# A change to a kernel

A Trainium2 kernel in raw Bass. Each change is traced through the code before it is run; then its result is given, and at the end why.

## The inputs

From the reference program:

~~~python
D_MODEL = 1024
BATCH = 1
SEQ = 512
DEPTH = 1
CHUNK = 64
EPS = 1e-6
A_HEADS = 8
A_KV_HEADS = 2
A_HEAD_DIM = 64
A_GROUP = A_HEADS // A_KV_HEADS
A_WINDOW = 128
A_WINDOW_CHUNKS = A_WINDOW // CHUNK
REL_BUCKETS = 32
REL_MAX_DIST = 128
B_HEADS = 4
B_KEY_DIM = 128
B_VAL_DIM = 128
B_CONV = 4
B_CONV_CH = 2 * B_HEADS * B_KEY_DIM + B_HEADS * B_VAL_DIM
MEM_LEN = 256
X_HEADS = 4
X_HEAD_DIM = 128
N_GROUPS = 4
EXPERTS_PER_GROUP = 8
N_EXPERTS = N_GROUPS * EXPERTS_PER_GROUP
TOP_K_IN_GROUP = 2
D_EXPERT = 256
IN_SIZES = (A_HEADS * A_HEAD_DIM, A_KV_HEADS * A_HEAD_DIM, A_KV_HEADS * A_HEAD_DIM,
            B_HEADS * B_KEY_DIM, B_HEADS * B_KEY_DIM, B_HEADS * B_VAL_DIM, B_HEADS * B_VAL_DIM,
            B_HEADS, B_HEADS, D_MODEL, D_MODEL)
IN_COLS = sum(IN_SIZES)
kernel_name = "hybrid_swa_gdn_hmoe_block"
~~~

The reference program's inputs, by name, type and shape:

~~~text
x: float32 [1, 512, 1024]
mem: float32 [1, 256, 1024]
rel_bias_table: float32 [32, 8]
norm_mix_g: float32 [1, 1024]
w_in: float32 [1, 1024, 4872]
a_sink: float32 [1, 8]
b_conv_w: float32 [1, 4, 1536]
b_A_log: float32 [1, 4]
b_dt_bias: float32 [1, 4]
b_norm_g: float32 [1, 128]
w_up_a: float32 [1, 512, 1024]
w_up_b: float32 [1, 512, 1024]
w_out: float32 [1, 1024, 1024]
norm_x_g: float32 [1, 1024]
norm_mem_g: float32 [1, 1024]
w_cq: float32 [1, 1024, 512]
w_ck: float32 [1, 1024, 512]
w_cv: float32 [1, 1024, 512]
w_co: float32 [1, 512, 1024]
norm_ffn_g: float32 [1, 1024]
w_group_router: float32 [1, 1024, 4]
b_group_router: float32 [1, 4]
w_expert_router: float32 [1, 1024, 32]
b_expert_router: float32 [1, 32]
w_exp_gate: float32 [1, 32, 1024, 256]
w_exp_up: float32 [1, 32, 1024, 256]
w_exp_down: float32 [1, 32, 256, 1024]
norm_final_g: float32 [1024]
~~~

## The kernel

This version passes the check below. Parts that the changes do not touch are left out, as marked.

~~~python
from contextlib import ExitStack
import numpy as np
# ... lines 3 to 8 stand in the diff
AX = mybir.AxisListType.X
P = 128
T = 512
NT = T // P
D = 1024
KD = D // P
EPS = 1e-6
A_HEADS, A_DIM, WIN = 8, 64, 64
A_KEYS = 3 * WIN
BIAS_W = 192
B_HEADS = 4
X_HEADS = 4
MEM = 256
NM = MEM // P
BUCKETS = 32
EXPERTS, GROUPS, PER_GROUP, FE = 32, 4, 8, 256
CAP = 64
ROUNDS = T // CAP
ROUND_SLOTS = CAP * EXPERTS
SLOTS = T * EXPERTS
PAD_TOKEN = 1 << 20
LEVELS = [1, 2, 4, 8, 16, 32, 64]
BANKS = 8
# ... lines 32 to 38 stand in the diff
BIG = 1e30
C_AQ, C_AK, C_BQ, C_BZ, C_AB, C_GA, C_GB = 0, 512, 768, 2304, 2816, 2824, 3848
K_ID, K_INCL, K_STRICT, K_ONES, K_M1T, K_LEVEL = 0, 1, 2, 3, 4, 5
# ... lines 42 to 73 left out
def job_order():
    jobs = [("vec",)] + [("hT", "mix", t, q) for t in range(NT) for q in range(2)]
    jobs += [("conv", 0)]
    for i in range(1, 12):
        if i == 4:
            jobs.append(("bias",))
        jobs.append(("conv", i))
# ... lines 81 to 87 stand in the diff
            out += [(kind, a), (kind, b)]
        for n in range(1, len(LEVELS)):
            out += [("P", a, n), ("P", b, n)]
# ... lines 91 to 107 left out
    for k, job in enumerate(delta):
        jobs.append(job)
        while n < len(other) and n * len(delta) < (k + 1) * len(other):
            jobs.append(other[n])
            n += 1
# ... lines 113 to 119 stand in the diff
    jobs += [("cq", h) for h in range(X_HEADS)]
    jobs += [job for stage, t in [("xs", 0), ("xs", 1), ("xp", 0), ("xs", 2), ("xv", 0), ("xp", 1), ("xs", 3), ("xv", 1),
                                  ("xp", 2), ("co", 0), ("xv", 2), ("xp", 3), ("co", 1), ("xv", 3), ("co", 2)]
             for job in ([(stage, t)] if stage == "xv" else [(stage, t, 0), (stage, t, 1)])]
    ffn = [[("hT", "ffn", t, q) for q in range(2)] for t in range(NT)]
    jobs += ffn[0] + [("rt", 0), ("co", 3, 0)] + ffn[1] + [("co", 3, 1), ("rt", 1)] + ffn[2] + [("rt", 2)]
# ... lines 126 to 132 stand in the diff
    k = job[0]
    if k == "conv":
        return [("w_in", C_BQ + 256 * (job[1] // 2))]
    if k == "z":
        return [("w_in", C_BZ + 256 * job[1])]
    if k == "aq":
        return [("w_in", C_AQ), ("w_in", C_AQ + 256)]
    if k in ("ak", "av"):
        return [("w_in", C_AK)]
    if k == "ga":
        return [("w_in", C_GA + 256 * (job[1] // 2))]
    if k == "gb":
        return [("w_in", C_GB + 256 * (job[1] // 2))]
    if k in ("ua", "ub"):
        return [(k, 512 * (job[1] // 4))]
    if k == "wo":
        return [("wo", 256 * job[1])]
    if k == "ck":
        return [("ck", 256 * job[1])]
    if k == "cv":
        return [("cv", 0), ("cv", 256)]
    if k == "cq":
        return [("cq", 256 * (job[1] // 2))]
    if k == "co":
        return [("co", 512 * job[2])]
    return []
def program(nc, x, mem, rel_bias_table, norm_mix_g, w_in, a_sink, b_conv_w, b_A_log, b_dt_bias, b_norm_g,
# ... lines 160 to 162 left out
    jobs = job_order()
    at = {job: n for n, job in enumerate(jobs)}
    nth = {}
    for who in ("act", "dve"):
        for n, job in enumerate(j for j in jobs if emptied_by(j) == who):
            nth[job] = n + 1
    softmax_at = {jobs[at[("pt", t, 0)] - SOFTMAX_LEAD]: t for t in range(NT)}
    norm_at = {jobs[at[("ty", c)] - NORM_LEAD]: c for c in (0, 2)}
    chunks, last_use = [], {}
    for job in jobs:
        for c in chunks_of(job):
            if c not in last_use:
# ... lines 175 to 180 stand in the diff
    y_rows = nc.dram_tensor("y_rows", (ROUND_SLOTS, D), F32, kind="Internal").ap()
    y_more = nc.dram_tensor("y_more", (SLOTS - ROUND_SLOTS, D), F32, kind="Internal").ap()
    with ExitStack() as ctx:
        def sb(name, shape, dt=F32):
            return ctx.enter_context(nc.sbuf_tensor(name, shape, dt))
        def sem(name):
            return ctx.enter_context(nc.semaphore(name))
        bank = ctx.enter_context(nc.psum_tensor("bank", [P, BANKS, 512], F32))
        xres = sb("xres", [P, NT, D])
        hT = sb("hT", [P, KD, T])
        mT = hT
        rows = sb("rows", [P, 2, D])
        ring = sb("ring", [P, RING, CHUNK_W])
        cst = sb("cst", [P, K_ALL])
        ids = sb("ids", [P, NT], I32)
# ... lines 196 to 202 stand in the diff
                a = buf[:, top[0]:top[0] + words]
                top[0] += words
                assert top[0] <= limit, top[0]
                return a.rearrange(pattern, **kw) if pattern else a
            return cut
        cut = cutter(arena, arena_words)
# ... lines 209 to 211 left out
        zs = cut(NT * T, "p (i h d) -> p i h d", i=NT, h=B_HEADS)
        aqT = cut(4 * T, "p (i t) -> p i t", i=4)
        yaT = aqT
# ... lines 215 to 221 stand in the diff
        work = {}
        for name in ("e", "x", "a", "at", "xt", "bgk", "kd", "bv", "aqk", "w"):
            work[name] = cut(2 * T, "p (b h l) -> p b h l", b=2, h=B_HEADS)
        work["p"] = work["e"]
        u_sb = cut(T, "p (h l) -> p h l", h=B_HEADS)
# ... lines 227 to 243 stand in the diff
        gated = rt[:, 0:P]
        hid = gated
        gate_th = gated
        hidT = rt[:, P:2 * P]
        ysb = rows[:, :, :].rearrange("p t (b n) -> p (t b) n", n=512)[:, 0:DEEP]
        cut = cutter(tiny, 768)
# ... lines 250 to 256 left out
        squares, var, rstd, newton = cut(20), cut(32), cut(32), cut(32)
# ... lines 258 to 262 left out
        cut = cutter(rt, 1280)
# ... lines 264 to 270 left out
        before = cut(160, "p (t e) -> p t e", t=NT + 1)
# ... lines 272 to 288 left out
        first_in = sem("first_in")
        small_in = sem("small_in")
# ... lines 291 to 296 stand in the diff
        rstd_ready = sem("rstd_ready")
        rows_ready = sem("rows_ready")
# ... lines 299 to 320 left out
        merged_ready = sem("merged_ready")
# ... lines 322 to 325 left out
        pad_out, listed, idx_in = sem("pad_out"), sem("listed"), sem("idx_in")
        xg_clear = sem("xg_clear")
        w_loaded = [sem(f"w_loaded{b}") for b in range(UNROLL)]
        idx_set, gathering, turning, loading = sem("idx_set"), sem("gathering"), sem("turning"), sem("loading")
        gathered = [sem(f"gathered{b}") for b in range(UNROLL)]
# ... lines 331 to 342 left out
        def steps(eng, own):
# ... lines 344 to 350 left out
            def after(ins, s=own):
                ins.then_inc(s, 1)
                eng.wait_ge(s, count(s))
            def tell(s):
                eng.sem_inc(s, 1)
                count(s)
            return after, mark, tell, counted
        def job_done(eng, job):
            eng.wait_ge(done, at[job] + 1)
        def job_empty(eng, job):
# ... lines 361 to 366 stand in the diff
            _, n, tp = job
            return zs[:, 2 * tp:2 * tp + 2, 2 * n:2 * n + 2, :].rearrange("p t h d -> p t (h d)")
        def scores_of(t):
            n = A_KEYS if t else P
# ... lines 371 to 374 left out
        HALF = P // 2
# ... lines 376 to 379 left out
        first = [
# ... lines 381 to 403 left out
        def chunk_source(c, lo):
            kind, c0 = c
# ... lines 406 to 410 left out
        def expert_parts(b):
            w = arena[:, b * EW:(b + 1) * EW] if b < UNROLL - 1 else ring[:, :, :].rearrange("p r w -> p (r w)")
            return [w[:, 0:KD * FE].rearrange("p (k f) -> p k f", k=KD),
                    w[:, KD * FE:2 * KD * FE].rearrange("p (k f) -> p k f", k=KD),
                    w[:, 2 * KD * FE:EW].rearrange("p (k n) -> p k n", k=2)]
        def expert_sources(e):
            pick = bass.ds(e, 1) if not isinstance(e, int) else slice(e, e + 1)
            return [w_exp_gate[0, pick].rearrange("o (p k) f -> (o p) k f", k=KD),
                    w_exp_up[0, pick].rearrange("o (p k) f -> (o p) k f", k=KD),
                    w_exp_down[0, pick].rearrange("o (k p) n -> (o p) k n", p=P)]
        @block.sync
# ... lines 422 to 431 stand in the diff
                if n == RING - 1:
# ... lines 433 to 476 stand in the diff
                parts, sources = expert_parts(b), expert_sources(i * UNROLL + b)
                sp.wait_ge(w_loaded[(b - 2) % UNROLL], i * 48 + (48 if b >= 2 else 0))
                sp.sem_inc(loading, 1)
                sp.wait_ge(gu_done, i * UNROLL + (b + 1 - UNROLL))
                for n in range(2):
                    sp.dma_start(parts[n], sources[n]).then_inc(w_loaded[b], 16)
                sp.wait_ge(down_done, i * UNROLL + (b + 1 - UNROLL))
                sp.dma_start(parts[2], sources[2]).then_inc(w_loaded[b], 16)
# ... lines 485 to 490 left out
            with sp.If(most > CAP):
                sp.wait_ge(down_done, EXPERTS)
                for r, e, n in rounds(sp):
                    sp.wait_ge(more_down, n + 1)
                    sp.dma_start(idx_all[0:CAP, :], slot_token.rearrange("(s e) o -> s (e o)", e=EXPERTS)[bass.ds(r * CAP, CAP), :]).then_inc(more_idx_in, 16)
                    for part, src in zip(expert_parts(UNROLL - 1), expert_sources(e)):
                        sp.dma_start(part, src).then_inc(more_w, 16)
            for t in range(NT):
                sp.wait_ge(fin_ready, t + 1)
                sp.dma_start(out[0, t * P:(t + 1) * P, :], xres[:, t, :]).then_inc(out_done, 16)
            sp.wait_ge(out_done, 16 * NT)
# ... lines 502 to 512 stand in the diff
                    for ch in (norm_at[job], norm_at[job] + 1):
                        o_c = o_sb[:, ch % 2]
# ... lines 515 to 546 left out
            pool.wait_ge(pad_out, 16)
# ... lines 548 to 557 left out
            def gather(i, count):
                for b in range(count):
                    if not isinstance(i, int) or i * UNROLL + b >= DEEP:
                        pool.wait_ge(turned, i * UNROLL + (b + 1 - DEEP))
                    col = idx_all[0:CAP, i * UNROLL + b:i * UNROLL + b + 1] if isinstance(i, int) else idx_all[0:CAP, bass.ds(i * UNROLL + b, 1)]
                    pool.tensor_copy(idx[b][0:CAP, :], col).then_inc(idx_set, 1)
                    pool.wait_ge(idx_set, i * UNROLL + b + 1)
# ... lines 565 to 572 left out
            def pick(table, slots, bound, sems):
                for t in range(NT):
                    for j in range(2):
                        pool.indirect_dma_start(out=arena[:, (2 * t + j) * D:(2 * t + j + 1) * D], out_offset=None, in_=table,
                                                in_offset=bass.IndirectOffsetOnAxis(ap=slots[j][:, t:t + 1], axis=0),
                                                bounds_check=bound, oob_is_err=False).then_inc(sems[2 * t + j], 16)
# ... lines 579 to 596 left out
        def _(pe):
            def chunk_here(c):
                pe.wait_ge(chunk_in[place[c] % RING], 32 * (place[c] // RING + 1))
            def sums(o, pairs):
# ... lines 601 to 613 stand in the diff
                    return pe.transpose(o[:, 0:n], vec_rows[0:n, :], ident[0:n, 0:n])
                if k == "bias":
                    return sums(o[0:A_HEADS, 0:BIAS_W], [(table[0:BUCKETS, :], cst[0:BUCKETS, K_BUCKET:K_BUCKET + BIAS_W])])
                if k == "hT":
                    _, phase, t, q = job
                    if phase == "ffn":
                        pe.wait_ge(hrow_ready, t + 1)
                    else:
                        pe.wait_ge(rows_ready, NORM_TILES[phase] + t + 1)
# ... lines 623 to 636 stand in the diff
                        pe.wait_ge(small_in, SMALL)
                    pe.wait_ge(sq_ready, i + 1)
                    for t in range(NT):
                        ins = sums(o[:, t:t + 1], [(conv_sq[:, i % 2, t * P:(t + 1) * P], const(K_ONES)[:, 0:1])])
                    return ins
                if k == "ab":
                    for t in range(NT):
                        ins = sums(o[:, 8 * t:8 * t + 8], [(hT[:, kk, t * P:(t + 1) * P], w_ab[:, kk, :]) for kk in range(KD)])
                    return ins
# ... lines 646 to 652 stand in the diff
                    sums(o[:, 0:16], [(const(K_INCL), g_tok)])
                    return sums(o[:, 16:32], [(const(K_ONES), g_tok)])
                if k == "aq":
                    j = job[1]
                    for kk in range(KD):
                        for v, c in enumerate(chunks_of(job)):
                            ins = pe.matmul(o[HALF * v:HALF * v + HALF, :], wide(c)[:, kk, 64 * j:64 * j + 64], hT[:, kk, :],
                                            start=(kk == 0), stop=(kk == KD - 1))
# ... lines 661 to 667 stand in the diff
                    if t == 0 and g == 0:
                        for need in (("aq", 3), ("ak",)):
                            job_empty(pe, need)
                    v, n = g // 2, A_KEYS if t else P
                    first = t * P - WIN if t else 0
# ... lines 673 to 688 left out
                if k == "pv":
# ... lines 690 to 692 left out
                    for v in range(2):
                        pairs = [(av[:, t, HALF * v:HALF * v + HALF], pt_own[:, 4 * v:4 * v + 4, :])]
# ... lines 695 to 698 left out
                if k in ("G", "kk", "qk", "tA", "tk", "tAT", "tv", "w", "u", "o1", "o2", "S", "ty", "P", "XP", "PX"):
# ... lines 700 to 708 left out
                    for s, v in waits.get(k, []):
# ... lines 710 to 724 left out
                    for h in range(B_HEADS):
                        pairs = {
# ... lines 727 to 738 left out
                        turn = {"tA": lambda: w["x"][:, h], "tAT": lambda: w["a"][:, h], "tk": lambda: qkv[:, 4 + h, tok],
                                "tv": lambda: qkv[:, 8 + h, tok], "ty": lambda: zs[:, c, h]}
                        if k in turn:
                            ins = pe.transpose(oh4[:, h], turn[k](), ident)
                        else:
# ... lines 744 to 761 stand in the diff
                    for i in range(2):
                        ins = sums(o[:, MEM * i:MEM * i + MEM], [(wide(chunks_of(job)[0])[:, kk, P * i:P * i + P], memT[:, kk, :]) for kk in range(KD)])
                    return ins
                if k == "cv":
                    m = job[1]
                    for i, c in enumerate(chunks_of(job)):
                        ins = sums(o[:, 256 * i:256 * i + 256], [(memT[:, kk, m * P:(m + 1) * P], wide(c)[:, kk, :]) for kk in range(KD)])
# ... lines 769 to 776 stand in the diff
                    for i in range(2):
                        h = 2 * hp + i
                        ins = sums(o[:, MEM * i:MEM * i + MEM], [(cqT[:, h, t * P:(t + 1) * P], ckT[:, h, :])])
                    return ins
                if k == "xp":
                    _, t, hp = job
# ... lines 783 to 787 left out
                if k == "xv":
                    t = job[1]
                    job_empty(pe, ("xp", t, 1))
                    for h in range(X_HEADS):
                        ins = sums(oh4[:, h], [(cv[:, m, h * P:(h + 1) * P], probT[t % 2][:, h, m, :]) for m in range(NM)])
                    return ins
# ... lines 794 to 800 stand in the diff
                    return sums(o[:, 0:36], [(hT[:, kk, t * P:(t + 1) * P], w_rt[:, kk, :]) for kk in range(KD)])
                if k == "pos":
# ... lines 803 to 815 left out
            def turn(b, s):
                pe.sem_inc(turning, 1)
                for kk in range(KD):
                    src = xg[:, b % DEEP, :].rearrange("p (d k) -> p k d", k=KD)[:, kk, :]
# ... lines 820 to 840 left out
            def expert(i, b, turn_next):
                e1 = i * UNROLL + b + 1
                pe.wait_ge(w_loaded[b], 48 * i + 48)
# ... lines 844 to 873 left out
        def _(act):
            after, _, _, _ = steps(act, step["act"])
            def copy(o, i, s, scale=1.0):
# ... lines 877 to 899 stand in the diff
                e = emptied["act"]
                if k == "o2":
# ... lines 902 to 907 left out
                if k == "bias":
                    act.wait_ge(biasf_ready, 1)
                    act.dma_start(bias_rows, bias_f[0:A_HEADS, :].rearrange("p (o c) -> p o c", o=1).to_broadcast([A_HEADS, WIN, BIAS_W])).then_inc(bias_out, 16)
                    act.wait_ge(bias_out, 16)
                    act.wait_ge(bias_clear, 1)
                    for lo in (0, WIN):
                        src = bass.AP(tensor=bias_rows.tensor, offset=bias_rows.offset + WIN - 1,
                                      ap=[[BIAS_W - 1, WIN], [WIN * BIAS_W, A_HEADS], [1, 2 * WIN]])
                        act.dma_start(bias[lo:lo + WIN, :, lo:lo + 2 * WIN], src).then_inc(bias_in, 16)
# ... lines 917 to 970 left out
                if k == "tAT":
                    copy(work["at"][:, c % 2], oh4, e)
                if k == "w":
                    copy(work["w"][:, c % 2], oh4, e, scale=-1.0)
                if k == "u":
# ... lines 976 to 981 stand in the diff
                    norm_rows("mem", NM, lambda t: rows[:, t, :])
                if k == "ck":
                    copy(ckT[:, 2 * c:2 * c + 2, :], o.rearrange("p (h m) -> p h m", h=2), e)
                if k == "cv":
                    copy(cv[:, c, :], o, e)
                if k == "wo" and job[1:] == (3, 1):
                    act.wait_ge(res_ready, 1)
                    job_done(act, ("hT", "mem", NM - 1, 1))
                    norm_rows("x", NT, lambda t: xres[:, t, :])
                if k == "cq":
                    copy(cqT[:, c, :], o, e)
                if k == "xs":
                    _, t, hp = job
# ... lines 995 to 1002 stand in the diff
                                                   scale=float(P) ** -0.5, accum_out=stat[:, 8 + h:9 + h])
                        after(ins, e if i else step["act"])
                if k == "xp":
                    if job[1] >= 2 and c == 0:
# ... lines 1007 to 1019 stand in the diff
                if k == "rt" and c == NT - 1:
                    act.wait_ge(grp_ready, 1)
# ... lines 1022 to 1027 left out
            def act_experts(i, count):
                for b in range(count):
# ... lines 1030 to 1033 left out
                    act.wait_ge(y_out[y], i * (32 * UNROLL // DEEP) + 32 * (b // DEEP) + 32)
                    nc.scalar.activation(ysb[:, y, :], bank[:, 4 + b % 2, :], ACT.Copy).then_inc(y_sb, 1)
                    act.wait_ge(y_sb, e1 + 2)
                    for half in range(2):
                        dst = y_rows.rearrange("(s e) n -> s e n", e=EXPERTS)[0:CAP, bass.ds(i * UNROLL + b, 1), 512 * half:512 * half + 512]
                        act.dma_start(dst.rearrange("s o n -> s (o n)"), ysb[CAP * half:CAP * half + CAP, y, :]).then_inc(y_out[y], 16)
# ... lines 1040 to 1045 left out
            with act.If(most > CAP):
# ... lines 1047 to 1050 left out
                for r, e, n in rounds(act):
# ... lines 1052 to 1057 left out
                    for half in range(2):
                        dst = y_more.rearrange("(s e) n -> s e n", e=EXPERTS)[bass.ds(r * CAP - CAP, CAP), bass.ds(e, 1), 512 * half:512 * half + 512]
                        act.dma_start(dst.rearrange("s o n -> s (o n)"), ysb[CAP * half:CAP * half + CAP, 0, :]).then_inc(more_out, 16)
# ... lines 1061 to 1066 left out
        def _(dve):
# ... lines 1068 to 1078 left out
            def rms(base, n, s=None):
                dve.wait_ge(squared, base + n)
# ... lines 1081 to 1084 left out
            def tap(i, s):
                n = 3 * KD + 12 * (3 - s) + i
                return cols[:, n:n + 1]
# ... lines 1088 to 1093 stand in the diff
                mine = emptied_by(job) == "dve"
                if job in norm_at:
                    ch = norm_at[job]
                    job_empty(dve, ("o2", ch + 1))
# ... lines 1098 to 1112 left out
                if k == "bias":
                    after(nc.vector.tensor_copy(bias_f[0:A_HEADS, :], o[0:A_HEADS, 0:BIAS_W]), biasf_ready)
                    tell(e)
                if k == "hT" and mine:
# ... lines 1117 to 1122 stand in the diff
                    for s in range(1, 4):
                        ins = stt(out=y[:, s:T], in0=o[:, 0:T - s], scalar=tap(c, s), in1=y[:, s:T], op0=ALU.mult, op1=ALU.add)
                        if s < 3:
# ... lines 1126 to 1194 left out
                if k in ("kk", "qk"):
                    b, dst, dec = c % 2, *(("x", "a") if k == "kk" else ("aqk", "e"))
                    dve.wait_ge(dec_ready, 2 * c + (1 if k == "kk" else 2))
# ... lines 1198 to 1238 left out
                if k in ("ua", "ub"):
                    job_empty(dve, ("g" + k[1], c))
                    g = (gate_a if k == "ua" else gate_b)[:, c, :]
                    if k == "ua" and c == 0:
                        job_done(dve, ("gb", 7))
                    if k == "ua":
                        after(stt(out=mT[:, c, :], in0=g, scalar=1.0, in1=o, op0=ALU.add, op1=ALU.mult), e)
                    else:
# ... lines 1247 to 1252 stand in the diff
                    after(stt(out=xs, in0=o.rearrange("p (t c) -> p t c", t=2), scalar=0.5, in1=xs, op0=ALU.mult, op1=ALU.add), e)
                    if (q, tp) == (3, 1):
# ... lines 1255 to 1260 stand in the diff
                    _, t, hp = job
                    job_done(dve, job)
                    nm = stat[:, 4 + 2 * hp:6 + 2 * hp]
# ... lines 1264 to 1270 left out
                if k == "co":
                    _, t, n = job
                    xs = xres[:, t, 512 * n:512 * n + 512]
# ... lines 1274 to 1281 left out
                            job_done(dve, ("hT", "ffn", tile - 2, 1))
# ... lines 1283 to 1331 left out
            def dve_experts(i, count):
                for b in range(count):
                    e1 = i * UNROLL + b + 1
                    dve.wait_ge(turned, e1)
                    nc.vector.tensor_copy(xgT[:, b % 2, :, :], bank[:, 0, :].rearrange("p (k s) -> p k s", k=KD)).then_inc(turned_sb, 1)
# ... lines 1337 to 1347 left out
            with dve.If(most > CAP):
                for r, e, n in rounds(dve):
                    dve.wait_ge(more_turned, n + 1)
                    nc.vector.tensor_copy(xgT[:, 0, :, :], bank[:, 0, :].rearrange("p (k s) -> p k s", k=KD)).then_inc(more_turned_sb, 1)
# ... lines 1352 to 1391 left out
~~~

## The check

Each version is built for the chip and then run in the instruction-level simulator with its race detector on. The run must end, and the outputs must be finite and agree with the reference within bounds. A version can fail by a data race, a semaphore race, a deadlock, NaN or inf, wrong values, a read of memory that it has not written, or a refusal by the build. The simulator fills memory that was never written with NaN and refuses most reads of bytes that still belong to an earlier tile.

## Change 1, to the kernel above

~~~diff
--- before.py
+++ after.py
@@ -3,6 +3,7 @@
 import concourse.bass as bass
 from concourse import mybir
 F32 = mybir.dt.float32
+F32R = mybir.dt.float32r
 I32 = mybir.dt.int32
 ALU = mybir.AluOpType
 ACT = mybir.ActivationFunctionType
@@ -32,7 +33,6 @@
 RING = 3
 CHUNK_W = 2048
 UNROLL = 6
-EARLY = 4
 EW = 2 * KD * FE + 2 * D
 TURNS, REST = divmod(EXPERTS, UNROLL)
 DEEP = 3
@@ -81,7 +81,7 @@
         if i >= 3 and i - 3 < 8:
             jobs.append(("ss", i - 3))
     jobs += [("ab",), ("z", 0, 0), ("gcum",), ("z", 0, 1), ("z", 1, 0), ("z", 1, 1)]
-    jobs += [("aq", j) for j in range(4)] + [("ak",), ("av",)]
+    jobs += [("ak",), ("av",)] + [("aq", j) for j in range(4)]
     def chunk_pair(a, b):
         out = []
         for kind in ("G", "kk", "qk", "tA", "tk", "tAT", "tv"):
@@ -113,7 +113,7 @@
     jobs += [("gb", f) for f in range(3)] + [("ty", 2), ("ty", 3)] + [("gb", f) for f in range(3, 8)]
     jobs += [("hT", "mem", t, q) for t in range(NM) for q in range(2)]
     jobs += [("ck", 0), ("ck", 1)]
-    jobs += [(k, f) for f in range(8) for k in ("ua", "ub")]
+    jobs += [(k, f) for k in ("ua", "ub") for f in range(8)]
     jobs += [("wo", q, tp) for q in range(4) for tp in range(2)]
     jobs += [("cv", 0), ("cv", 1)]
     jobs += [("hT", "x", t, q) for t in range(NT) for q in range(2)]
@@ -126,7 +126,8 @@
     jobs += ffn[3] + [("rt", 3), ("pos",)]
     return jobs
 SOFTMAX_LEAD, NORM_LEAD = 3, 3
-ON_ACT = {"o2", "tAT", "w", "u", "ty", "ga", "gb", "pt", "pv", "aq", "ak", "av", "ck", "cv", "cq", "xs", "xp", "xv"}
+ON_ACT = {"o2", "tAT", "w", "u", "ty", "ga", "gb", "pt", "pv", "aq", "ak", "av", "ck", "cv", "cq", "xs", "xp"}
+SPLIT = {"conv", "z", "ak", "av", "ua", "ub", "wo", "cq", "co"}
 def emptied_by(job):
     return "act" if job[0] in ON_ACT or job[:2] == ("hT", "ffn") else "dve"
 def chunks_of(job):
@@ -175,6 +176,16 @@
                 chunks.append(c)
             last_use[c] = job
     place = {c: n for n, c in enumerate(chunks)}
+    first_use = {}
+    for job in jobs:
+        for c in chunks_of(job):
+            first_use.setdefault(c, job)
+    split_chunks = [c for c in chunks if first_use[c][0] in SPLIT]
+    part_of = {c: m for m, c in enumerate(split_chunks)}
+    split_at = {}
+    said = {("ua", 0): ("gb", 5), ("ua", 512): ("gb", 7), ("co", 512): ("xs", 0, 0)}
+    for m, c in enumerate(split_chunks[1:], 1):
+        split_at[said.get(c) or first_use[split_chunks[m - 1]]] = m
     bias_rows = nc.dram_tensor("bias_rows", (A_HEADS, WIN, BIAS_W), F32, kind="Internal").ap()
     h_rows = nc.dram_tensor("h_rows", (T, D), F32, kind="Internal").ap()
     slot_token = nc.dram_tensor("slot_token", (SLOTS, 1), I32, kind="Internal").ap()
@@ -196,7 +207,11 @@
         tiny = sb("tiny", [P, 768])
         rt = sb("rt", [P, 1280])
         arena_words = 32768
-        arena = sb("arena", [P, arena_words])
+        with nc.sbuf_tensor("arena", [P, arena_words], F32) as arena:
+            pass
+        sb("arena_below", [P, arena_words // 2])
+        h_hi, h_lo = sb("h_hi", [P, KD, T], F32R), sb("h_lo", [P, KD, T], F32R)
+        w_part = sb("w_part", [P, 2, 2, CHUNK_W], F32R)
         def cutter(buf, limit, start=0):
             top = [start]
             def cut(words, pattern=None, **kw):
@@ -215,7 +230,7 @@
         ybT = qkv[:, 8:12, :]
         akT = cut(T)
         av = cut(NT * P, "p (i t) -> p i t", i=NT)
-        bias = cut(A_HEADS * A_KEYS, "p (h k) -> p h k", h=A_HEADS)
+        bias = rows[:, :, :].rearrange("p t d -> p (t d)")[:, 0:A_HEADS * A_KEYS].rearrange("p (h k) -> p h k", h=A_HEADS)
         score = cut(A_HEADS * A_KEYS)
         pt_own = cut(A_HEADS * P, "p (h k) -> p h k", h=A_HEADS)
         pt_prev = cut(A_HEADS * P, "p (h k) -> p h k", h=A_HEADS)
@@ -227,17 +242,16 @@
         state = cut(T, "p (h l) -> p h l", h=B_HEADS)
         o_sb = cut(2 * T, "p (b h l) -> p b h l", b=2, h=B_HEADS)
         conv_y, conv_th, conv_sq = gate_a[:, 0:2, :], gate_a[:, 2:4, :], gate_a[:, 4:6, :]
-        cut = cutter(arena, arena_words, EARLY * EW)
-        ckT = cut(X_HEADS * MEM, "p (h m) -> p h m", h=X_HEADS)
-        cv = cut(NM * X_HEADS * P, "p (m c) -> p m c", m=NM)
-        cqT = cut(X_HEADS * T, "p (h t) -> p h t", h=X_HEADS)
-        oxT = cqT
-        prob, probT = cut(X_HEADS * MEM), cut(X_HEADS * MEM)
-        ring_p = ring[:, place[("cq", 256)] % RING, :]
-        prob = [v.rearrange("p (h m) -> p h m", h=X_HEADS) for v in (prob, ring_p[:, 0:X_HEADS * MEM])]
-        probT = [v.rearrange("p (h m t) -> p h m t", h=X_HEADS, m=NM) for v in (probT, ring_p[:, X_HEADS * MEM:])]
-        memT = cut(KD * MEM, "p (k m) -> p k m", k=KD)
-        gain_ffn, gain_out = arena[:, arena_words - 2 * D:arena_words - D], arena[:, arena_words - D:arena_words]
+        memT = arena[:, 10240:12288].rearrange("p (k m) -> p k m", k=KD)
+        cqT = arena[:, 12288:14336].rearrange("p (h t) -> p h t", h=X_HEADS)
+        ckT = arena[:, 14336:15360].rearrange("p (h m) -> p h m", h=X_HEADS)
+        cv = arena[:, 15360:16384].rearrange("p (m c) -> p m c", m=NM)
+        hT_flat = hT[:, :, :].rearrange("p k t -> p (k t)")
+        prob = [hT_flat[:, D * n:D * n + D].rearrange("p (h m) -> p h m", h=X_HEADS) for n in range(2)]
+        probT = [hT_flat[:, D * n:D * n + D].rearrange("p (h m t) -> p h m t", h=X_HEADS, m=NM) for n in (2, 3)]
+        gain_slot = place[("cq", 256)] % RING
+        gain_ffn, junk = ring[:, gain_slot, 0:D], ring[:, gain_slot, D:2 * D]
+        gain_out = arena[:, arena_words - D:arena_words]
         cut = cutter(hT[:, :, :].rearrange("p k t -> p (k t)"), KD * T)
         xg = cut(DEEP * D, "p (b d) -> p b d", b=DEEP)[0:CAP]
         xgT = cut(2 * KD * CAP, "p (b k s) -> p b k s", b=2, k=KD)
@@ -291,6 +305,10 @@
         mem_in = sem("mem_in")
         gains_in = sem("gains_in")
         chunk_in = [sem(f"chunk_in{i}") for i in range(RING)]
+        w_hi, w_lo = sem("w_hi"), sem("w_lo")
+        h_hi_ready = {k: sem("h_hi_" + k) for k in ("mix", "x", "y", "m", "ox")}
+        h_lo_ready = {k: sem("h_lo_" + k) for k in ("mix", "x", "y", "m")}
+        m_lo_pool = sem("m_lo_pool")
         done = sem("done")
         emptied = {"act": sem("emptied_act"), "dve": sem("emptied_dve")}
         squared = sem("squared")
@@ -361,6 +379,14 @@
             eng.wait_ge(emptied[emptied_by(job)], nth[job])
         def chunk(c):
             return ring[:, place[c] % RING, :]
+        def chunk_free(eng, c):
+            if c in part_of:
+                eng.wait_ge(w_lo, part_of[c] + 1)
+            else:
+                job_done(eng, last_use[c])
+        def parts_free(eng, m):
+            if m >= 2:
+                job_done(eng, last_use[split_chunks[m - 2]])
         def bank_of(job):
             return bank[:, at[job] % BANKS, :]
         def zs_of(job):
@@ -422,10 +448,11 @@
         def _(sp):
             for t in range(NT):
                 sp.dma_start(xres[:, t, :], x[0, t * P:(t + 1) * P, :]).then_inc(x_in[t], 16)
-            pieces = [(b, i) for b in range(EARLY) for i in range(3)]
+            def load_part(b, i):
+                sp.dma_start(expert_parts(b)[i], expert_sources(b)[i]).then_inc(w_loaded[b], 16)
             for n, c in enumerate(chunks):
                 if n >= RING:
-                    job_done(sp, last_use[chunks[n - RING]])
+                    chunk_free(sp, chunks[n - RING])
                 for lo in (0, HALF):
                     dst = chunk(c)[lo:lo + HALF, :].rearrange("p (k c) -> p k c", k=4 if c[0] in ("ua", "ub", "co") else 8)
                     sp.dma_start(dst, chunk_source(c, lo)).then_inc(chunk_in[n % RING], 16)
@@ -433,44 +460,34 @@
                     for dst, src in small:
                         sp.dma_start(dst, src).then_inc(small_in, 16)
                 if n == RING:
-                    job_done(sp, ("hT", "mix", NT - 1, 1))
+                    sp.dma_start(slot_token.rearrange("(p n) o -> p (n o)", p=P), pad_list).then_inc(pad_out, 16)
+                if n == place[("w_in", C_GB)] + 1:
+                    job_empty(sp, ("sc", NT - 1, 3))
                     sp.dma_start(rows[:, :, :], mem[0].rearrange("(t p) d -> p t d", p=P)).then_inc(mem_in, 16)
-                    sp.dma_start(slot_token.rearrange("(p n) o -> p (n o)", p=P), pad_list).then_inc(pad_out, 16)
-                if n >= place[("wo", 768)]:
-                    if pieces and pieces[0] == (0, 0):
-                        job_empty(sp, ("ub", 7))
-                        job_done(sp, ("ub", 7))
-                    for b, i in pieces[:3]:
-                        sp.dma_start(expert_parts(b)[i], expert_sources(b)[i]).then_inc(w_loaded[b], 16)
-                    del pieces[:3]
-            assert not pieces
-            job_done(sp, ("cv", 1))
-            job_empty(sp, ("cv", 1))
+                if n == place[("wo", 768)]:
+                    job_empty(sp, ("ub", 7))
+                    for i in range(3):
+                        load_part(0, i)
+                if n == place[("co", 0)]:
+                    job_done(sp, ("cv", 1))
+                    for i in range(3):
+                        load_part(1, i)
+            chunk_free(sp, ("cq", 256))
             sp.dma_start(gain_ffn, norm_ffn_g[0:1, :].to_broadcast([P, D])).then_inc(gains_in, 16)
-            last_in = {slot: max((last_use[c] for c in chunks if place[c] % RING == slot), key=at.get) for slot in range(RING)}
-            last_in[place[("cq", 256)] % RING] = ("xv", NT - 1)
-            def load_part(b, i):
-                sp.dma_start(expert_parts(b)[i], expert_sources(b)[i]).then_inc(w_loaded[b], 16)
-            def write_row(t):
+            chunk_free(sp, chunks[-1])
+            for slot in range(RING):
+                if slot != gain_slot:
+                    load_part(UNROLL - 1, slot)
+            for t in range(NT):
                 sp.wait_ge(hrow_ready, t + 1)
                 sp.dma_start(h_rows[t * P:(t + 1) * P, :], rows[:, t % 2, :]).then_inc(hrow_out[t % 2], 16)
-            write_row(0)
-            job_done(sp, ("xv", NT - 1))
-            load_part(EARLY, 0)
-            load_part(EARLY, 2)
-            for slot in range(RING):
-                if last_in[slot][0] != "co":
-                    load_part(EARLY + 1, slot)
-            write_row(1)
-            write_row(2)
+            job_done(sp, ("co", NT - 1, 1))
+            for b in range(2, UNROLL - 1):
+                for i in range(3):
+                    load_part(b, i)
             sp.wait_ge(squared, 10 + NT)
+            load_part(UNROLL - 1, gain_slot)
             sp.dma_start(gain_out, norm_final_g.rearrange("(o d) -> o d", o=1).to_broadcast([P, D])).then_inc(gains_in, 16)
-            write_row(3)
-            job_done(sp, ("co", NT - 1, 1))
-            load_part(EARLY, 1)
-            for slot in range(RING):
-                if last_in[slot][0] == "co":
-                    load_part(EARLY + 1, slot)
             sp.wait_ge(listed, 16 * 2 * NT)
             sp.dma_start(idx_all[0:CAP, :], slot_token.rearrange("(s e) o -> s (e o)", e=EXPERTS)[0:CAP, :]).then_inc(idx_in, 16)
             def load_expert(i, b):
@@ -502,11 +519,24 @@
         @block.gpsimd
         def _(pool):
             after, _, _, _ = steps(pool, step["pool"])
+            def low_part(m):
+                c = split_chunks[m]
+                parts_free(pool, m)
+                pool.wait_ge(chunk_in[place[c] % RING], 32 * (place[c] // RING + 1))
+                pool.wait_ge(w_hi, m + 1)
+                after(pool.tensor_tensor(w_part[:, m % 2, 1, :], chunk(c), w_part[:, m % 2, 0, :].bitcast(F32), ALU.subtract), w_lo)
+            low_part(0)
+            job_done(pool, ("hT", "mix", NT - 1, 1))
             after(pool.memset(bias[:, :, :], -BIG), bias_clear)
             pool.wait_ge(small_in, SMALL)
             after(pool.tensor_scalar(gain_b, gain_b, 0.5, None, ALU.mult))
             for job in jobs:
                 k, c = job[0], job[-1]
+                if job in split_at:
+                    low_part(split_at[job])
+                if k == "ub" and c < 4:
+                    pool.wait_ge(h_hi_ready["m"], c + 1)
+                    after(pool.tensor_tensor(h_lo[:, c, :], mT[:, c, :], h_hi[:, c, :].bitcast(F32), ALU.subtract), m_lo_pool)
                 if job in norm_at:
                     pool.wait_ge(o_ready, norm_at[job] // 2 + 1)
                     pool.wait_ge(zs_ready, 4)
@@ -601,13 +631,29 @@
                 for n, (l, r) in enumerate(pairs):
                     ins = pe.matmul(o, l, r, start=(n == 0), stop=(n == len(pairs) - 1))
                 return ins
+            def split_sums(o, pairs):
+                for n, ((l_hi, l_lo), (r_hi, r_lo)) in enumerate(pairs):
+                    pe.matmul(o, l_hi, r_hi, start=(n == 0), stop=False)
+                    pe.matmul(o, l_hi, r_lo, start=False, stop=False)
+                    ins = pe.matmul(o, l_lo, r_hi, start=False, stop=(n == len(pairs) - 1))
+                return ins
+            def w_parts(c, kk, lo, n, k=KD):
+                start = kk * (CHUNK_W // k) + lo
+                return [w_part[:, part_of[c] % 2, i, start:start + n] for i in range(2)]
+            def h_parts(kk, columns=slice(0, T)):
+                return h_hi[:, kk, columns], h_lo[:, kk, columns]
             def wide(c, k=KD):
                 return chunk(c).rearrange("p (k c) -> p k c", k=k)
             def emit(job):
                 k, o = job[0], bank_of(job)
                 oh4 = o.rearrange("p (h l) -> p h l", h=4)
                 for c in chunks_of(job):
-                    chunk_here(c)
+                    if k in SPLIT:
+                        pe.wait_ge(w_hi, part_of[c] + 1)
+                        pe.wait_ge(w_lo, part_of[c] + 1)
+                    else:
+                        chunk_here(c)
+                c0 = chunks_of(job)[0] if chunks_of(job) else None
                 if k == "vec":
                     pe.wait_ge(first_in, FIRST)
                     n = 3 * KD + 48
@@ -623,14 +669,15 @@
                     for j in range(4):
                         ins = pe.transpose(oh4[:, j], rows[:, t % 2, (4 * q + j) * P:(4 * q + j + 1) * P], ident)
                     return ins
-                if k in ("conv", "ga", "gb", "ak"):
-                    if k == "conv":
-                        c, off = chunks_of(job)[0], P * (job[1] % 2)
-                        if job[1] == 0:
-                            job_empty(pe, ("hT", "mix", NT - 1, 1))
-                    else:
-                        c, off = chunks_of(job)[0], 0 if k == "ak" else P * (job[1] % 2)
-                    return sums(o, [(wide(c)[:, kk, off:off + P], hT[:, kk, :]) for kk in range(KD)])
+                if k in ("conv", "ak"):
+                    if job == ("conv", 0):
+                        pe.wait_ge(h_hi_ready["mix"], 2 * NT)
+                        pe.wait_ge(h_lo_ready["mix"], 2 * NT)
+                    off = P * (job[1] % 2) if k == "conv" else 0
+                    return split_sums(o, [(w_parts(c0, kk, off, P), h_parts(kk)) for kk in range(KD)])
+                if k in ("ga", "gb"):
+                    off = P * (job[1] % 2)
+                    return sums(o, [(wide(c0)[:, kk, off:off + P], hT[:, kk, :]) for kk in range(KD)])
                 if k == "ss":
                     i = job[1]
                     if i == 0:
@@ -646,7 +693,7 @@
                 if k == "z":
                     for i in range(2):
                         t = 2 * job[2] + i
-                        ins = sums(o[:, 256 * i:256 * i + 256], [(hT[:, kk, t * P:(t + 1) * P], wide(chunks_of(job)[0])[:, kk, :]) for kk in range(KD)])
+                        ins = split_sums(o[:, 256 * i:256 * i + 256], [(h_parts(kk, slice(t * P, (t + 1) * P)), w_parts(c0, kk, 0, 256)) for kk in range(KD)])
                     return ins
                 if k == "gcum":
                     pe.wait_ge(g_ready, 1)
@@ -661,7 +708,7 @@
                     return ins
                 if k == "av":
                     for t in range(NT):
-                        ins = sums(oh4[:, t], [(hT[:, kk, t * P:(t + 1) * P], wide(("w_in", C_AK))[:, kk, P:2 * P]) for kk in range(KD)])
+                        ins = split_sums(oh4[:, t], [(h_parts(kk, slice(t * P, (t + 1) * P)), w_parts(c0, kk, P, P)) for kk in range(KD)])
                     return ins
                 if k == "sc":
                     _, t, g = job
@@ -744,18 +791,21 @@
                             ins = sums(oh4[:, h], pairs[k]())
                     return ins
                 if k in ("ua", "ub"):
-                    f, src = job[1], yaT if k == "ua" else ybT
+                    f = job[1]
                     if f == 0:
-                        job_empty(pe, ("pv", NT - 1) if k == "ua" else ("ty", NT - 1))
-                    off = P * (f % 4)
-                    return sums(o, [(wide(chunks_of(job)[0], 4)[:, kk, off:off + P], src[:, kk, :]) for kk in range(4)])
+                        for sems in (h_hi_ready, h_lo_ready):
+                            pe.wait_ge(sems["y"], 1 if k == "ua" else 2)
+                    off, first = P * (f % 4), 0 if k == "ua" else 4
+                    return split_sums(o, [(w_parts(c0, kk, off, P, 4), h_parts(first + kk)) for kk in range(4)])
                 if k == "wo":
                     _, q, tp = job
                     if q == 0 and tp == 0:
-                        pe.wait_ge(merged_ready, KD)
+                        pe.wait_ge(h_hi_ready["m"], KD)
+                        pe.wait_ge(m_lo_pool, 4)
+                        pe.wait_ge(h_lo_ready["m"], 4)
                     for i in range(2):
                         t = 2 * tp + i
-                        ins = sums(o[:, 256 * i:256 * i + 256], [(mT[:, kk, t * P:(t + 1) * P], wide(chunks_of(job)[0])[:, kk, :]) for kk in range(KD)])
+                        ins = split_sums(o[:, 256 * i:256 * i + 256], [(h_parts(kk, slice(t * P, (t + 1) * P)), w_parts(c0, kk, 0, 256)) for kk in range(KD)])
                     return ins
                 if k == "ck":
                     job_empty(pe, ("hT", "mem", NM - 1, 1))
@@ -769,8 +819,9 @@
                     return ins
                 if k == "cq":
                     h = job[1]
-                    job_empty(pe, ("hT", "x", NT - 1, 1))
-                    return sums(o, [(wide(chunks_of(job)[0])[:, kk, P * (h % 2):P * (h % 2) + P], hT[:, kk, :]) for kk in range(KD)])
+                    pe.wait_ge(h_hi_ready["x"], 2 * NT)
+                    pe.wait_ge(h_lo_ready["x"], 2 * NT)
+                    return split_sums(o, [(w_parts(c0, kk, P * (h % 2), P), h_parts(kk)) for kk in range(KD)])
                 if k == "xs":
                     _, t, hp = job
                     job_empty(pe, ("cq", X_HEADS - 1))
@@ -794,7 +845,8 @@
                 if k == "co":
                     _, t, n = job
                     job_empty(pe, ("xv", t))
-                    return sums(o, [(oxT[:, kk, t * P:(t + 1) * P], wide(chunks_of(job)[0], 4)[:, kk, :]) for kk in range(4)])
+                    pe.wait_ge(h_hi_ready["ox"], t + 1)
+                    return split_sums(o, [(h_parts(kk, slice(t * P, (t + 1) * P)), w_parts(c0, kk, 0, 512, 4)) for kk in range(4)])
                 if k == "rt":
                     t = job[1]
                     job_empty(pe, ("hT", "ffn", t, 1))
@@ -877,23 +929,40 @@
                 after(nc.scalar.activation(o, i, ACT.Copy, scale=scale), s)
             for dst, src in first:
                 act.dma_start(dst, src).then_inc(first_in, 16)
+            def high_part(m):
+                c = split_chunks[m]
+                parts_free(act, m)
+                act.wait_ge(chunk_in[place[c] % RING], 32 * (place[c] // RING + 1))
+                copy(w_part[:, m % 2, 0, :], chunk(c), w_hi)
+            def high_of_hT(phase, t):
+                for q in range(2):
+                    job_empty(act, ("hT", phase, t, q))
+                    copy(h_hi[:, 4 * q:4 * q + 4, t * P:(t + 1) * P], hT[:, 4 * q:4 * q + 4, t * P:(t + 1) * P], h_hi_ready[phase])
             def norm_rows(phase, tiles, source):
                 base = NORM_TILES[phase]
                 for t in range(tiles):
-                    junk = rows[:, t % 2, :] if phase != "mem" else score[:, 0:D]
+                    dst = rows[:, t % 2, :] if phase != "mem" else score[:, 0:D]
                     if phase == "mix":
                         act.wait_ge(x_in[t], 16)
-                    after(nc.scalar.activation(junk, source(t), ACT.Square, accum_out=squares[:, base + t:base + t + 1]), squared)
+                    after(nc.scalar.activation(dst, source(t), ACT.Square, accum_out=squares[:, base + t:base + t + 1]), squared)
+                if phase == "mix":
+                    high_part(0)
                 act.wait_ge(rstd_ready, {"mix": 1, "mem": 2, "x": 3}[phase])
                 for t in range(tiles):
                     if t >= 2:
                         job_done(act, ("hT", phase, t - 2, 1))
                     after(nc.scalar.activation(rows[:, t % 2, :], source(t), ACT.Copy, scale=rstd[:, base + t:base + t + 1]), rows_ready)
+                    if phase != "mem" and t:
+                        high_of_hT(phase, t - 1)
+                if phase != "mem":
+                    high_of_hT(phase, tiles - 1)
             norm_rows("mix", NT, lambda t: xres[:, t, :])
             for n, job in enumerate(jobs):
                 k, o = job[0], bank_of(job)
                 oh4 = o.rearrange("p (h l) -> p h l", h=4)
                 c = job[-1]
+                if job in split_at:
+                    high_part(split_at[job])
                 mine = emptied_by(job) == "act"
                 if mine:
                     job_done(act, job)
@@ -976,6 +1045,16 @@
                     copy(u_sb[:, :, :], oh4, e)
                 if k == "ty":
                     copy(ybT[:, :, c * P:(c + 1) * P], oh4, e)
+                if job == ("gb", 5):
+                    job_done(act, job)
+                    for n, (y, need) in enumerate(((yaT, ("pv", NT - 1)), (ybT, ("ty", NT - 1)))):
+                        job_empty(act, need)
+                        copy(h_hi[:, 4 * n:4 * n + 4, :], y, h_hi_ready["y"])
+                if k == "ub":
+                    for kk in [c] if c < 4 else range(4, KD) if c == KD - 1 else []:
+                        job_done(act, job)
+                        act.wait_ge(merged_ready, kk + 1)
+                        copy(h_hi[:, kk, :], mT[:, kk, :], h_hi_ready["m"])
                 if job == ("gb", 0):
                     act.wait_ge(mem_in, 16)
                     job_done(act, ("pt", NT - 1, 3))
@@ -995,8 +1074,8 @@
                     act.wait_ge(xmax_ready, 3 * t + hp + 1)
                     if t >= 2 and hp == 0:
                         job_done(act, ("xp", t - 2, 1))
-                    if t == 1 and hp == 0:
-                        job_done(act, ("cq", X_HEADS - 1))
+                    if t == 0 and hp == 0:
+                        act.wait_ge(h_lo_ready["x"], 2 * NT)
                     for i in range(2):
                         h = 2 * hp + i
                         ins = nc.scalar.activation(prob[t % 2][:, h, :], o[:, MEM * i:MEM * i + MEM], ACT.Exp, bias=stat[:, 4 + h:5 + h],
@@ -1007,13 +1086,14 @@
                         job_done(act, ("xv", job[1] - 2))
                     copy(probT[job[1] % 2][:, 2 * c:2 * c + 2, :, :].rearrange("p h m t -> p (h m) t"), oh4, e)
                 if k == "xv":
-                    copy(oxT[:, :, c * P:(c + 1) * P], oh4, e)
+                    job_done(act, job)
+                    copy(h_hi[:, 0:4, c * P:(c + 1) * P], oh4, h_hi_ready["ox"])
                 if k == "co" and c == 1:
                     t = job[1]
                     job_empty(act, job)
                     if t == 0:
-                        job_empty(act, ("cv", 1))
-                    after(nc.scalar.activation(gain_out, xres[:, t, :], ACT.Square, accum_out=squares[:, 10 + t:11 + t]), squared)
+                        act.wait_ge(w_lo, part_of[("cq", 256)] + 1)
+                    after(nc.scalar.activation(junk, xres[:, t, :], ACT.Square, accum_out=squares[:, 10 + t:11 + t]), squared)
                 if job[:2] == ("hT", "ffn"):
                     _, _, t, q = job
                     copy(hT[:, 4 * q:4 * q + 4, t * P:(t + 1) * P], oh4, e)
@@ -1088,6 +1168,10 @@
             def silu(i):
                 dve.wait_ge(th_ready, i + 1)
                 after(stt(out=qkv[:, i, :], in0=conv_th[:, i % 2, :], scalar=1.0, in1=conv_y[:, i % 2, :], op0=ALU.add, op1=ALU.mult), silu_ready)
+            def low_of_hT(phase, t, q):
+                dve.wait_ge(h_hi_ready[phase], 2 * t + q + 1)
+                s = (slice(0, P), slice(4 * q, 4 * q + 4), slice(t * P, (t + 1) * P))
+                after(tt(h_lo[s], hT[s], h_hi[s].bitcast(F32), ALU.subtract), h_lo_ready[phase])
             for job in jobs:
                 k, o, c = job[0], bank_of(job), job[-1]
                 oh4 = o.rearrange("p (h l) -> p h l", h=4)
@@ -1117,6 +1201,12 @@
                     _, phase, t, q = job
                     dst = (memT if phase == "mem" else hT)[:, 4 * q:4 * q + 4, t * P:(t + 1) * P]
                     after(tt(dst, oh4, gcol[phase][:, 4 * q:4 * q + 4].rearrange("p (h o) -> p h o", o=1).to_broadcast([P, 4, P]), ALU.mult), e)
+                    if phase != "mem":
+                        if t:
+                            low_of_hT(phase, t - 1, q)
+                        if t == NT - 1 and q == 1:
+                            low_of_hT(phase, t, 0)
+                            low_of_hT(phase, t, 1)
                 if k == "conv":
                     y = conv_y[:, c % 2, :]
                     after(ts(y, o, tap(c, 0), None, ALU.mult))
@@ -1247,6 +1337,9 @@
                         after(stt(out=g, in0=g, scalar=1.0, in1=o, op0=ALU.add, op1=ALU.mult), e)
                         dve.wait_ge(e, nth[("ua", c)])
                         after(tt(mT[:, c, :], mT[:, c, :], g, ALU.add), merged_ready)
+                        for kk in range(4, KD) if c == KD - 1 else []:
+                            dve.wait_ge(h_hi_ready["m"], kk + 1)
+                            after(tt(h_lo[:, kk, :], mT[:, kk, :], h_hi[:, kk, :].bitcast(F32), ALU.subtract), h_lo_ready["m"])
                 if k == "wo":
                     _, q, tp = job
                     xs = xres[:, 2 * tp:2 * tp + 2, 256 * q:256 * q + 256]
@@ -1255,6 +1348,14 @@
                         dve.wait_ge(e, nth[job])
                         tell(res_ready)
                         rms(NORM_TILES["x"], NT, rstd_ready)
+                if job == ("gb", 5):
+                    for n, y in enumerate((yaT, ybT)):
+                        dve.wait_ge(h_hi_ready["y"], n + 1)
+                        after(tt(h_lo[:, 4 * n:4 * n + 4, :], y, h_hi[:, 4 * n:4 * n + 4, :].bitcast(F32), ALU.subtract), h_lo_ready["y"])
+                if k == "xv":
+                    dve.wait_ge(h_hi_ready["ox"], c + 1)
+                    s = (slice(0, P), slice(0, 4), slice(c * P, (c + 1) * P))
+                    after(tt(h_lo[s], oh4, h_hi[s].bitcast(F32), ALU.subtract), e)
                 if k == "gb" and c == 1:
                     rms(NORM_TILES["mem"], NM, rstd_ready)
                 if k == "xs":
~~~

### Trace

1. The hunks in order.
 - F32R is added and EARLY removed. `ak`, `av` now precede `aq`, and all `ua` precede all `ub`.
 - `xv` leaves ON_ACT, so DVE empties it. SPLIT is new.
 - `split_chunks`, `part_of`, `split_at` schedule hi/lo weight parts.
 - `arena` is opened and closed, and `arena_below`, `h_hi`, `h_lo`, `w_part` are allocated afterwards.
 - `bias` moves to `rows`; `memT`, `cqT`, `ckT`, `cv`, `prob`, `probT`, `gain_ffn`, `junk` get new places.
 - New semaphores are `w_hi`, `w_lo`, `h_hi_ready`, `h_lo_ready`, `m_lo_pool`. `chunk_free` and `parts_free` are new.
 - SP's load order and expert preloads change.
 - Pool makes low parts and four low parts of mT.
 - PE uses `split_sums`, three matmuls per pair.
 - ACT makes high parts and, inside `norm_rows`, high copies of hT.
 - DVE makes low copies of hT, yaT/ybT, mT and xv.

2. Space. `arena_below` is 16384 words, `h_hi` and `h_lo` 4096 each, `w_part` 2*2*2048 = 8192. The sum is 32768, the arena's own size, so the total does not grow. The aliases depend on the freed range being handed out again in order. `memT` at 10240, `cqT` at 12288, `ckT` at 14336 and `cv` at 15360 are plainly chosen to stop at 16384, where `h_hi` would start. The allocator's code is not shown; nothing further rests on it.

3. Are the split keys unique and fed? For conv chunk 1 the key is ("conv",0); for z they are ("conv",10) and ("z",0,0); for ak ("z",1,0). The `ua` chunks use ("gb",5) and ("gb",7). Then come ("ua",4), ("ub",0), ("ub",4), ("wo",0,0), ("wo",1,0), ("wo",2,0), ("wo",3,0), ("cq",0), ("cq",2), ("xs",0,0). All differ. `parts_free(eng, m)` waits the last use of part m-2, which sits on the same slot m%2. Pool's `pool.wait_ge(w_hi, m + 1)` orders the subtraction after the copy, so `w_lo` implies that both readers of the ring chunk are finished. `chunk_free` is therefore enough for the reload.

4. Can the mix phase of `norm_rows` stall? At t = 1 ACT issues row 1, then `high_of_hT("mix", 0)` waits for two empties by DVE. DVE empties (0,0) and (0,1) before its first `low_of_hT`, which comes only under `if t:`. At DVE job (1,0), the wait for `h_hi_ready["mix"]` >= 1 is met by ACT's copy of (0,0). For the last tile, the job numbers are `vec` = 0 and hT mix = 1 to 8. Job 8 reuses bank 0 from `vec`, which is not in ON_ACT, so DVE empties it. No ACT work stands between, and the counts end at 8 and 8, matching `2 * NT`.

5. Bias in `rows`: Pool waits `job_done(pool, ("hT", "mix", NT - 1, 1))` before the memset, so PE has read every row. The mem load waits `job_empty(sp, ("sc", NT - 1, 3))`, after the last bias add. That wait sits after the load of the second C_GB chunk, and later chunks serve only gb 4 onward, so SP does not starve the scores.

6. Expert preloads. Expert 0 covers words 0 to 6143 and waits ub 7 emptied. Expert 1 covers 6144 to 12287, memT included, and waits cv 1 done on PE. Expert 2 onward waits the last `co`. `gain_slot` is third from last in chunk order, so neither co chunk uses it; its reload waits `squared` at 10 + NT, past the last `junk` write. The layout holds where it can be seen.

7. The x phase of `norm_rows` needs the same trip as step 4, with its neighbours. ACT calls it inside the loop body of job ("wo",3,1): `norm_rows("x", NT, lambda t: xres[:, t, :])`. The job list then reads `jobs += [("cv", 0), ("cv", 1)]` followed by the eight ("hT","x",t,q). Let cv 0 have index a. Then cv 1 is a+1, hT x (0,0) is a+2, (2,0) is a+6, (2,1) is a+7, (3,0) is a+8 and (3,1) is a+9.

8. Banks are `at[job] % BANKS` with BANKS = 8. So hT x (3,0) at a+8 takes cv 0's bank and (3,1) takes cv 1's bank. `cv` is in ON_ACT, and its evacuation is ACT's `copy(cv[:, c, :], o, e)` in the iteration for cv 0, which follows the whole body of ("wo",3,1).

9. Does ACT leave that body before hT x (3,0)? Before the change, the last wait in `norm_rows` was `job_done(act, ("hT", phase, t - 2, 1))` at t = 3, that is (1,1) at index a+5. Its bank was last held by a wo job emptied by DVE, so ACT left and copied cv 0. The change adds `high_of_hT(phase, tiles - 1)`, whose first line is `job_empty(act, ("hT", phase, t, q))` with t = 3, q = 0. That needs DVE to empty job a+8, which needs PE to issue it.

10. Run by hand: rows 0 and 1 pass; `high_of_hT("x",0)` passes; row 2 waits (0,1) done; `high_of_hT("x",1)` passes; row 3 waits (1,1); `high_of_hT("x",2)` needs (2,1) at a+7, whose bank came from wo (3,1), emptied by DVE, so it passes. `high_of_hT("x",3)` then needs (3,0). PE must wait for cv 0's bank to be emptied by ACT, and ACT sits in this wait. ACT waits for DVE, DVE for PE, PE for ACT.

11. Could another line break the cycle? PE's bank wait stands in left-out lines. A bank still holding unread cv 0 cannot be overwritten without a wait: the matching `job_empty` is what makes the eight-bank rotation usable at all, since nothing else printed orders the reuse of cv 0's bank. No other engine empties `cv`: `emptied_by` returns "act" for it. DVE's `low_of_hT("x",1,·)` and `("x",2,·)` do not hold it up either, since at job (3,0) it stops at `done`. Without the PE wait it would be a PSUM overwrite; with it the cycle is closed on every schedule.

12. The remaining places come later. `xv` is written high by ACT after `job_done` and low by DVE after `h_hi_ready["ox"]`; ACT's read of the bank precedes DVE's. `prob` over hT waits `h_lo_ready["x"]` at t = 0. Neither is reached first.

13. Forecast: the aliases and part slots appear ordered, but ACT waits inside job ("wo",3,1) for hT x (3,0), whose bank cannot be free until ACT handles cv 0. This stall does not depend on timing, so a deadlock is expected.

Verdict before the run: it deadlocks (chance of passing: 5 in 100).

### Result

The version failed with a data race.

~~~text
RaceCondition: Single-core race (core 0)
WRITE(arena) without proper synchronization with prior op READ(arena) which is DVE instruction #400, but this WRITE is only synchronized with DVE instructions through #399. The current op is SDMA packets on HWDGE queue of SP (qSPDynamicHW) engines 0,1,2,3,4,5,6,7,8,9,10,11,12,13,14,15 (#77 on engine 0).
Prior Instruction I-6702 : DVE TensorTensor wait:S[emptied_dve]>=162 out=[dt.float32@hT_set+3584:[[4096, 128], [1, 512]]] in=[dt.float32@hT_set+3584:[[4096, 128], [1, 512]], dt.float32@arena_set+3584:[[32768, 128], [1, 512]]] op=AluOpType.add  update:S[merged_ready]++1
Current Instruction I-157 :  SP DMACopy out=[dt.float32@arena_set+2048:[[32768, 128], [1, 2048]]] in=[dt.float32@in_w_exp_up_set:[[2048, 128], [1, 2048]]] queue=qSPDynamicHW mode=Copy oob_is_err=True cce_op=AluOpType.bypass single_packet=False ant_dge_precooked=True  update:S[w_loaded0]+=16
~~~

## Trying a fix

The message pairs SP's load of expert 0's up weights, arena words 2048 to 4095, with DVE #400, the add of `gate_b` chunk 7 at word 3584 that raises `merged_ready`. SP waits only for ub 7 to be emptied: `emptied_dve` is raised by the `stt`, #399, and the add still reads `g` afterwards. Before the change, loading ("wo", 768) waited for PE's last use of ("wo", 0), which comes after `merged_ready` KD. `chunk_free` now waits for `w_lo` instead, and that cover is gone. Step 6 accepted the wait. A repair must wait for the last read: `merged_ready` at KD, at the load itself. Behind this race stands the cycle of steps 7 to 11; the last x-tile copy must follow ACT's copy of cv 1.

~~~diff
--- before.py
+++ after.py
@@ -466,5 +466,5 @@
                     sp.dma_start(rows[:, :, :], mem[0].rearrange("(t p) d -> p t d", p=P)).then_inc(mem_in, 16)
                 if n == place[("wo", 768)]:
-                    job_empty(sp, ("ub", 7))
+                    sp.wait_ge(merged_ready, KD)
                     for i in range(3):
                         load_part(0, i)
@@ -955,5 +955,5 @@
                     if phase != "mem" and t:
                         high_of_hT(phase, t - 1)
-                if phase != "mem":
+                if phase == "mix":
                     high_of_hT(phase, tiles - 1)
             norm_rows("mix", NT, lambda t: xres[:, t, :])
@@ -1064,4 +1064,6 @@
                 if k == "cv":
                     copy(cv[:, c, :], o, e)
+                    if c == NM - 1:
+                        high_of_hT("x", NT - 1)
                 if k == "wo" and job[1:] == (3, 1):
                     act.wait_ge(res_ready, 1)
~~~

All eight adds precede `merged_ready` 8, so no `gate_b` read remains when expert 0 arrives. ACT leaves ("wo", 3, 1), frees both cv banks, then makes the last two x high parts; `h_hi_ready["x"]` still reaches 8 in the same order, and DVE's low parts follow. No space changes. The risk lies in the later phases, which the run never reached: the `xv` split, the ring's gain slot and lines left out. Chance of passing: 77 in 100.

The patched version passed the check.

The pass confirms that `merged_ready` at KD puts the preload behind the eight adds: the race is cured. It was not run on a chip. The wait replaces an earlier one and gives up only the start of that load before the adds end. No run tested the moved x-tile copy alone: that the cycle "stands" behind the race still rests on PE's bank wait, in left-out lines, and should have read likely.

## Why change 1 failed

The rule that the message states decides: a write must be synchronized with the prior read, so a count raised before the last read does not cover it. In the passing kernel the cover was transitive, through PE's own wait for the merge. The Trainium skill's overview calls unsynchronized access to the same memory a real hazard: on a chip the add could read expert weights in place of the gate if the DMA lands first (not run).

The trace in hindsight. Step 6 went wrong in its close, "The layout holds where it can be seen." Its line "Expert 0 covers words 0 to 6143 and waits ub 7 emptied." matches the code, but the step took the empty count as the last use of the gates. Step 3 rightly found `chunk_free` enough for the ring slot, but did not ask what else the removed `job_done` had ordered. Listing that wait with PE's `merged_ready` wait would have shown the race.

Step 6 also says "Expert 2 onward waits the last `co`"; two ring parts of expert 5 load earlier. Step 13's "the aliases and part slots appear ordered" is false for expert 0 over the gates, and the first run stopped at that race, not at the forecast deadlock.

The deadlock of steps 7 to 11 recounts correctly: cv 0 at a and hT x (3,0) at a+8 share a bank. It is likely real but lies later, and no run shows it. The patched version does not have it: ACT copies both cv banks before it waits for the last x tile.

To carry over. When a wait on a consumer's finish is replaced by an earlier signal, list every buffer the old wait ordered through other engines, and check that what the write still waits for is ordered after the last read of the bytes being overwritten, whether that reader raises the semaphore itself or another engine raises it after waiting for that reader.
